# A change to a kernel

A Trainium2 kernel in raw Bass. Each change is traced through the code before it is run; then its result is given, and at the end why.

## The inputs

From the reference program:

~~~python
D_MODEL = 1024
BATCH = 1
SEQ = 512
DEPTH = 2
GRID_W = 64
N_MEM = 256
HEAD_DIM = 64
N_BRANCH = 4
BRANCH_WIDTH = D_MODEL // N_BRANCH
IN_WIDTH = 9 * BRANCH_WIDTH
RET_HEADS = BRANCH_WIDTH // HEAD_DIM
RET_CHUNK = 128
ROPE_THETA = 10000.0
POOL_WINDOWS = (2, 4, 8, 16)
POOL_GROUPS = len(POOL_WINDOWS)
POOL_GROUP_DIM = BRANCH_WIDTH // POOL_GROUPS
NA_HEADS = BRANCH_WIDTH // HEAD_DIM
NA_WIN_ROWS = 8
NA_WIN_COLS = 16
NA_QBLOCK_COLS = 16
NA_KBLOCK_COLS = 2 * NA_QBLOCK_COLS
MEM_HEADS = BRANCH_WIDTH // HEAD_DIM
FF_HIDDEN = -(-8 * D_MODEL // (3 * 256)) * 256
NEG_INF = -1e30
EPS = 1e-6
MEM_LEN = 256
NORM_EPS = 1e-6
BLOCK = 128
SWA_HEADS = 8
SWA_KV_HEADS = 2
SWA_WINDOW = 128
MLA_HEADS = 8
MLA_Q_RANK = 384
MLA_KV_RANK = 256
MLA_NOPE_DIM = 64
MLA_ROPE_DIM = 32
MLA_V_DIM = 64
A_Q = SWA_HEADS * HEAD_DIM
A_KV = SWA_KV_HEADS * HEAD_DIM
EVEN_IN = A_Q + 2 * A_KV + MLA_Q_RANK + MLA_KV_RANK + MLA_ROPE_DIM
DIL_HEADS = D_MODEL // HEAD_DIM
X_HEADS = 4
def setup_inputs(seed=0):
    out = dict(first_inputs(seed))
    for name, value in second_inputs(seed + 1).items():
        if name != "x":
            out[name + "_2"] = value
    return out
def setup_inputs(seed=0):
    import zlib
    import numpy as np
    out = dict(_drawn_inputs(seed))
    spreads = {}
    factors = {'norm_mem_g': 8.0,
     'ret_norm_g': 6.57,
     'pool_scale': 4.115,
     'na_q_norm_g': 8.0,
     'na_k_norm_g': 8.0,
     'na_rpb': 8.0,
     'mem_q_norm_g': 8.0,
     'mem_k_norm_g': 8.0,
     'norm_ffn_g': 2.91,
     'l0_mix_norm_2': 8.0,
     'l0_sinks_2': 64.0,
     'l0_q_norm_2': 8.0,
     'l0_kv_norm_2': 8.0,
     'l0_x_norm_2': 8.0,
     'l0_mem_norm_2': 8.0,
     'l0_ffn_norm_2': 8.0,
     'l1_mix_norm_2': 8.0,
     'l1_x_norm_2': 8.0,
     'l1_mem_norm_2': 8.0,
     'l1_ffn_norm_2': 25.116,
     'final_norm_2': 7.848}
    for name, (base, spread) in spreads.items():
        noise = np.random.default_rng([zlib.crc32(name.encode()), seed]).standard_normal(out[name].shape)
        drawn = base * np.exp(spread * noise) if base else spread * noise
        out[name] = __import__('jax').numpy.asarray(drawn.astype(out[name].dtype))
    for name, factor in factors.items():
        out[name] = (out[name] * factor).astype(out[name].dtype)
    return out
~~~

## The kernel

This version passes the check below. Parts that the changes do not touch are left out, as marked.

~~~python
from contextlib import ExitStack, contextmanager
import numpy as np
import concourse.bass as bass
from concourse import mybir
F32 = mybir.dt.float32
F32R = mybir.dt.float32r
I32 = mybir.dt.int32
ACT = mybir.ActivationFunctionType
ALU = mybir.AluOpType
AX_X = mybir.AxisListType.X
P = 128
D = 1024
# ... lines 13 to 15 left out
KT = D // P
# ... lines 17 to 29 left out
RW, RA, RD = 4, 4, 2
RR = 2
COLS = {}
def _columns():
    at = 0
# ... lines 35 to 39 left out
    for name, n in (("b0_mix", 8), ("b0_qn", 3), ("b0_kvn", 2), ("b0_x", 8), ("b0_mem", 8), ("b0_ffn", 8),
                    ("b0_sink", 8), ("b1_mix", 8), ("b1_x", 8), ("b1_mem", 8), ("b1_ffn", 8), ("final", 8),
# ... lines 42 to 62 left out
CREDIT = {"pd_done": RD, "sq_used": 2, "acc_part": 2, "qk_full": 2, "e_full": 0, "pv_done": 2}
SAME = {"wsplit": "cdone", "sx_full": "acc_part", "hi_full": "split_full", "sq_full": "sq_used", "mrg_full": "mrg"}
class Counts:
# ... lines 66 to 70 left out
    def take(self, name):
        i = self.n.get(name, 0)
        self.n[name] = i + 1
        return i
    def at(self, name, i):
        return i + 1 + CREDIT.get(name, 0) + self.loop.get(SAME.get(name, name), 0)
    def last(self, name):
        return self.at(name, self.n.get(name, 0) - 1)
    def bank(self, i):
        return i % RA, i // RA + 2 + self.loop.get("banks", 0)
# ... lines 81 to 83 left out
    def repeat(self, eng, times, per):
# ... lines 85 to 87 left out
        with eng.Fori(0, times) as i:
            for name, k in per.items():
                self.loop[name] = old.get(name, 0) + i * k
            self.loop["banks"] = old.get("banks", 0) + i * (per.get("pa_done", 0) // RA)
            assert per.get("pa_done", 0) % RA == 0
            yield i
        for name in set(self.n) | set(per):
            went = self.n.get(name, 0) - first.get(name, 0)
            assert went == per.get(name, 0), (name, went, per.get(name, 0))
            self.n[name] = first.get(name, 0) + went * times
        for name in self.given:
            self.given[name] += (self.given[name] - given.get(name, 0)) * (times - 1)
# ... lines 100 to 102 left out
        self.ins, self.order = ins, order
    def then_inc(self, sem, by):
        self.ins.then_inc(sem, by)
        self.order.last, self.order.item = sem, None
        self.order.count(sem)
    def release(self, pa_done, i):
        self.ins.then_inc(pa_done[i % RA], 1)
        self.order.last, self.order.item = pa_done[i % RA], i
class InOrder:
    def __init__(self, eng, counts, nc):
        self.eng, self.counts, self.last, self.item = eng, counts, None, None
        self.vector, self.scalar = nc.vector, nc.scalar
    def count(self, sem):
        given = self.counts.given
        given[sem.name] = given.get(sem.name, 0) + 1
    def give(self, sem):
        self.eng.sem_inc(sem, 1)
        self.count(sem)
    def wait(self):
        if self.last and self.item is not None:
            self.eng.wait_ge(self.last, self.counts.bank(self.item)[1])
        elif self.last:
            c, name = self.counts, self.last.name
            self.eng.wait_ge(self.last, c.given[name] + CREDIT.get(name, 0) + c.loop.get(SAME.get(name, name), 0))
# ... lines 127 to 129 left out
    def tensor_tensor(self, *args):
        self.wait()
        return Signalled(self.vector.tensor_tensor(*args), self)
# ... lines 133 to 291 left out
def schedule(ph, after=()):
    n = len(ph.tiles)
    total = ph.pairs * n
    for s in range(0, total + 4, 2):
        p, a = divmod(s, n)
        if s < total:
            if a == 0:
                todo = ph.prepare(p + 1) if p + 1 < ph.pairs else list(after)
                share = BESIDE.get(len(todo))
# ... lines 301 to 310 left out
def build(nc, dram):
    ctx = ExitStack()
    with ctx:
        def sb(name, shape, dt=F32):
            return ctx.enter_context(nc.sbuf_tensor(name, shape, dt))
        def sem(name):
            return ctx.enter_context(nc.semaphore(name))
        x = sb("x_res", [P, KT, S])
        h_hi, h_lo = sb("h_hi", [P, KT, S], F32R), sb("h_lo", [P, KT, S], F32R)
# ... lines 320 to 329 left out
        pair2 = sb("pair2", [P, 2, S])
# ... lines 331 to 342 left out
        ident, blockones, ones, swap64, swap96 = (mats[:, k] for k in range(5))
# ... lines 344 to 350 left out
        acc = qs[:, 1]
# ... lines 352 to 360 left out
        mean, correction = pair2[:, 0], pair2[:, 1]
# ... lines 362 to 374 left out
        pa = [ctx.enter_context(nc.psum_tensor(f"pa{i}", [P, S], F32)) for i in range(RA)]
        pd = [ctx.enter_context(nc.psum_tensor(f"pd{i}", [P, S], F32)) for i in range(RD)]
        po = [ctx.enter_context(nc.psum_tensor(f"po{i}", [P, S], F32)) for i in range(2)]
# ... lines 378 to 396 left out
        t_full, hi_full, split_full = sem("t_full"), sem("hi_full"), sem("split_full")
# ... lines 398 to 410 left out
        sx_full = sem("sx_full")
        acc_part = sem("acc_part")
        acc_used = sem("acc_used")
# ... lines 414 to 445 left out
                    for j in range(RR):
                        sp.wait_ge(wsplit, (i - 1) * RR + j + 1)
                        sp.dma_start(raw[:, j], dram["w"][bass.ds(i * RR + j + ahead, 1)].rearrange("a p n -> (a p) n"))\
                          .then_inc(loaded[j], 16)
            n_front = len(FRONT)
            missing = 24 + 5 * KT - n_front
            for l in range(2):
                begin = l * (LAYER - missing)
                for k, row in enumerate(FRONT):
                    load(begin + k, l * LAYER + row)
                    if l == 0 and k == 1:
                        sp.dma_start(rope[:, 0:2], dram["rope1"]).then_inc(rope_in, 16)
                straight(begin + n_front, (l + 1) * (LAYER - missing), (l + 1) * missing)
            begin = 2 * (LAYER - missing)
            for k, row in enumerate(SECOND):
                if isinstance(row, int):
                    load(begin + k, 2 * LAYER + row)
                else:
                    load_halves(begin + k, 2 * LAYER + row[0], row[1])
            straight(begin + len(SECOND), NLOADED, 2 * missing + 3)
        @block.gpsimd
        def _(pool):
            def split(i, j, first):
                pool.wait_ge(loaded[j % RR], (i * (RW // RR) + j // RR + 1) * 16)
                if not first:
                    pool.wait_ge(cdone, (i - 1) * RW + j + 1)
                pool.sem_inc(turn, 1)
                for at in (0, 512):
                    half = slice(at, at + 512)
                    ins = nc.gpsimd.tensor_scalar(w_hi[:, j, half], raw[:, j % RR, half], 1.0, 1.0, ALU.mult, ALU.mult)
                ins.then_inc(rounded, 1)
                pool.wait_ge(rounded, i * RW + j + 1)
                for at in range(0, 1024, 256):
                    part = slice(at, at + 256)
                    ins = nc.gpsimd.tensor_tensor(w_lo[:, j, part], raw[:, j % RR, part], w_hi[:, j, part].bitcast(F32),
                                                  ALU.subtract)
                ins.then_inc(wsplit, 1)
            for j in range(RW):
                split(0, j, True)
            with pool.Fori(1, NLOADED // RW) as i:
                for j in range(RW):
                    split(i, j, False)
            for j in range(NLOADED % RW):
                split(NLOADED // RW, j, False)
        @block.tensor
        def _(pe):
            n = Counts()
            mm = nc.tensor.matmul
            def next_chunk():
                c = n.take("cdone")
                pe.wait_ge(wsplit, n.at("wsplit", c))
                return c % RW
            def bank_a():
                i = n.take("pa_done")
                wait_read(pe, n, i - RA)
                return pa[i % RA]
            def bank_d():
                i = n.take("pd_done")
                pe.wait_ge(pd_done, n.free("pd_done", i, RD))
                return pd[i % RD]
            def products(out, weights, acts, first=True, last=True, hold=None, waits=None):
                k_n = len(weights)
                for k in range(k_n):
                    if waits:
                        waits(k)
                    if hold and k == k_n - 1:
                        hold()
                    (wh, wl), (ah, al) = weights[k], acts[k]
                    for e, (a, b) in enumerate(((wh, ah), (wh, al), (wl, ah))):
                        ins = mm(out, a, b, start=(first and k == 0 and e == 0),
                                 stop=(last and k == k_n - 1 and e == 2))
                return ins
            def w_tile(slot, k, wide=P, base=0):
                a = base + k * wide
                return w_hi[:, slot, a:a + wide], w_lo[:, slot, a:a + wide]
            H = (h_hi, h_lo)
            B = (b_hi, b_lo)
            MN = (mn_hi, mn_lo)
            EARLY = (mne_hi, mne_lo)
            def act_tile(src, k, cols=slice(None)):
# ... lines 526 to 536 stand in the diff
                    i = n.take("sq_used")
                    pe.wait_ge(sq_full, n.at("sq_full", i))
                    mm(bank[:, 0:width], mat, sq[:, i % 2, 0:width], start=(k == 0), stop=(k == k_n - 1))\
                        .then_inc(sq_used, 1)
            def wait_splits():
                pe.wait_ge(split_full, n.last("split_full"))
            def prepared():
                for name in ("split_full", "acc_part"):
                    n.take(name)
            def stream_norm(final=False):
# ... lines 547 to 562 stand in the diff
                wait_read(pe, n, n.qs_item[i])
                n.take("pd_full")
                mm(bank[:, :], mat, qs[:, i], start=True, stop=True).then_inc(pd_full, 1)
                return n.take("qk_full")
            n.qs_item = [0, 0]
            n.qs_n = 0
            n.ready = {}
            n.vm_item = {}
            n.cross_items = []
            n.latents = {}
            def note_qs():
                n.qs_item[n.qs_n % 2] = n.n["pa_done"] - 1
                n.qs_n += 1
            def piece(ph, p, what):
                if what in ("Cq", "Ck"):
                    linear(bank_a()).then_inc(cdone, 1)
                    if ph.kind == "cross":
                        n.cross_items = n.cross_items[-7:] + [n.n["pa_done"] - 1]
                    elif ph.kind not in ("na", "mem"):
                        note_qs()
                elif what in ("Km", "Vm"):
                    bank = bank_a()
                    if (what, p) == ("Km", 0):
                        pe.wait_ge(split_full, n.last("split_full"))
                    linear(bank, MN, width=MEM).then_inc(cdone, 1)
                    n.vm_item[p] = n.n["pa_done"] - 1 if what == "Vm" else n.vm_item.get(p)
                elif what == "Tm":
                    bank = bank_a()
                    n.take("pa_full")
                    wait_read(pe, n, n.vm_item[p])
                    for i in range(MT):
                        ins = nc.tensor.transpose(bank[:, P * i:P * i + P],
                                                  turned[:, MEM * p + P * i:MEM * p + P * i + P], ident)
                    ins.then_inc(pa_full, 1)
                elif what in ("D", "X", "Dl"):
                    pass
                elif what in ("Cp", "Z"):
                    linear(bank_a()).then_inc(cdone, 1)
                elif what == "Cv":
                    linear(bank_a()).then_inc(cdone, 1)
                    n.vt_item = n.n["pa_done"] - 1
                elif what == "Mn":
                    for _ in range(KT // 2):
                        n.take("split_full")
                    n.early = n.last("split_full")
                elif what in ("Ms", "Mk"):
                    pass
                elif what == "M":
                    bank = bank_a()
                    pe.wait_ge(latent_sq_full, 5 + KT)
                    for k in range(KT):
                        ins = mm(bank[:, 0:MEM], ones, mem_early[:, k], start=(k == 0), stop=(k == KT - 1))
                    n.take("pa_full")
                    ins.then_inc(pa_full, 1)
                elif what in ("Kx", "Vx"):
                    bank = bank_a()
                    if (what, p) == ("Kx", 0):
                        pe.wait_ge(split_full, n.early)
                    linear(bank, EARLY, width=MEM).then_inc(cdone, 1)
                    n.vm_item[p] = n.n["pa_done"] - 1 if what == "Vx" else n.vm_item.get(p)
                elif what == "Tx":
                    bank = bank_a()
                    n.take("pa_full")
                    wait_read(pe, n, n.vm_item[p])
                    at = MEM * (p % 2)
                    for i in range(MT):
                        ins = nc.tensor.transpose(bank[:, P * i:P * i + P], turned[:, at + P * i:at + P * i + P], ident)
                    ins.then_inc(pa_full, 1)
                elif what == "Kr":
                    linear(bank_a()).then_inc(cdone, 1)
                    note_qs()
                elif what == "Rr":
                    rot(swap96)
                elif what in ("Qs", "Vs"):
                    pass
                elif what in ("Q", "V"):
                    k_n = 3 if what == "Q" else 2
                    bank = bank_a()
                    pe.wait_ge(latent_sq_full, 5 if what == "Q" else 2)
                    for k in range(k_n):
                        ins = mm(bank[:, :], ones, latent_sq[k], start=(k == 0), stop=(k == k_n - 1))
# ... lines 644 to 650 left out
                elif what == "U":
                    pe.wait_ge(split_full, n.latents["NV"])
                    s = next_chunk()
                    for i in range(ST):
                        bank = bank_a()
                        ins = products(bank[:, :], [(b_hi[:, 6 + k, P * i:P * i + P], b_lo[:, 6 + k, P * i:P * i + P])
                                                    for k in range(2)], [w_tile(s, k, 512) for k in range(2)])
# ... lines 658 to 662 left out
                elif what == "A":
# ... lines 664 to 667 left out
                    ins = linear(bank_a(), B, 4, 0, slot=n.half_slot, w_0=4 * (p % 2))
# ... lines 669 to 686 left out
                elif what == "Cm":
# ... lines 688 to 690 left out
                    for j in range(2):
                        ins = linear(bank_a(), H, 3, 4, slot=s, w_0=3 * j)
# ... lines 693 to 695 left out
                    linear(bank_a(), B, 2, 6, slot=s, w_0=6).then_inc(cdone, 1)
# ... lines 697 to 704 left out
            def run(steps):
                base, two = {}, []
                for what, ph, p, a in steps:
# ... lines 708 to 712 left out
                    if what == "S":
# ... lines 714 to 730 left out
                        mm(bank[:, 0:kn * P], lhs, keys[:, c0:c0 + kn * P], start=True, stop=True)\
# ... lines 732 to 741 left out
                    elif what == "O":
                        g = n.take("pv_done")
                        bank = po[p % 2]
# ... lines 745 to 757 left out
                        for dst, val, prob, k in order:
                            ins = mm(dst, val, prob, start=(k == 0), stop=(k == kn - 1))
# ... lines 760 to 765 left out
            def retention():
                item = {}
                for i in range(2 * ST + 1):
                    if i < 2 * ST:
# ... lines 770 to 772 left out
                        for j in range(2):
# ... lines 774 to 777 left out
                            mm(bank[:, :], kbuf[r, p, P * kt:P * kt + P], qbuf[r, p], start=True, stop=True)\
# ... lines 779 to 781 left out
                    if i >= 1:
# ... lines 783 to 786 left out
                        for j in range(2):
                            n.take("pv_done")
                            a = 512 * p + kt * P + HD * j
                            mm(po[p][HD * j:HD * j + HD, :], vbuf[:, a:a + HD], sm[:, 2 * ((i - 1) % 2) + j],
# ... lines 791 to 799 left out
            def pool_products():
                for m in range(2):
# ... lines 802 to 804 left out
                    for j in range(2):
                        r = slice(HD * j, HD * j + HD)
                        ins = mm(bank[r, :], poolw[r, m], qs[r, m], start=True, stop=True)
                    ins.then_inc(pool_out, 1)
                    n.take("split_full")
            def residual(src, k_n=KT, prepare=False, each=False):
                split = n.last("split_full")
                if not each:
                    pe.wait_ge(split_full, split - 1)
                per = {"cdone": 4, "pd_done": 4}
                if prepare:
                    per.update(split_full=4, acc_part=4)
                with n.repeat(pe, 2, per):
                    for m in range(4):
                        waits = (lambda k: pe.wait_ge(split_full, split - KT + 1 + k)) if each and m == 0 else None
                        linear(bank_d(), src, k_n, hold=lambda: pe.wait_ge(split_full, split), waits=waits)\
# ... lines 821 to 823 left out
            def ffn(last=False, memory_next=False):
                stream_norm()
                for number, g in enumerate(GROUPS):
# ... lines 827 to 844 left out
                    if ends and last:
                        for _ in range(KT):
                            n.take("acc_part")
            def gates():
# ... lines 849 to 855 left out
                for m in range(KT):
                    s = next_chunk()
                    for b in range(4):
                        ins = linear(bank_d(), B, 2, 2 * b, slot=s, w_0=2 * b)
# ... lines 860 to 869 left out
            def memory_root():
                square_sum(KT, ones, MEM)
            def memory(ph):
# ... lines 873 to 876 left out
                split = n.last("split_full")
                item = {}
                n.cross_items.clear()
                for what, m in steps:
# ... lines 881 to 883 left out
                    if (what, m) == ("V", 0):
                        pe.wait_ge(split_full, split)
                    if what == "V":
                        linear(bank_a(), MN, width=MEM).then_inc(cdone, 1)
# ... lines 888 to 896 left out
                    else:
                        linear(bank_a(), MN, width=MEM).then_inc(cdone, 1)
# ... lines 899 to 903 left out
            for l in range(2):
# ... lines 905 to 910 left out
                assert n.n.get("pd_done", 0) % RD == 0
# ... lines 912 to 928 left out
            def half_residual():
                split = n.last("split_full")
                pe.wait_ge(split_full, split - 1)
                for c in range(4):
                    s = next_chunk()
                    for m in range(2):
                        ins = linear(bank_d(), B, 4, 4, slot=s, w_0=4 * m,
                                     hold=lambda: pe.wait_ge(split_full, split))
# ... lines 937 to 956 left out
        def _(act):
# ... lines 958 to 963 left out
            def full_a(by_chunk, sums=False):
# ... lines 965 to 967 left out
                elif sums:
                    for _ in range(sums):
                        k = n.take("summed")
# ... lines 971 to 974 left out
            def take_a(out, fn=ACT.Copy, by_chunk=True, view=None, **kw):
# ... lines 976 to 978 left out
                src = pa[i % RA][:, :] if view is None else view(pa[i % RA])
                f(out, src, fn, **kw).release(pa_done, i)
                return i
            def square(src, width=S):
                i = n.take("sq_used")
                act.wait_ge(sq_used, n.free("sq_used", i, 2))
                f(sq[:, i % 2, 0:width], src, ACT.Square).then_inc(sq_full, 1)
            def root(out, size, width=S, k_n=1):
                i = full_a(False, k_n)
                f(out, pa[i % RA][:, 0:width], ACT.Ln, bias=epst[:, 0:1], scale=1.0 / size).release(pa_done, i)
# ... lines 989 to 991 left out
            def hi(dst, src, scale=1.0):
                n.take("split_full")
                f(dst, src, ACT.Copy, scale=scale).then_inc(hi_full, 1)
            def hi_t(dst, width=S):
                g = n.take("t_full")
                act.wait_ge(t_full, n.at("t_full", g))
                hi(dst, t[:, g % 2, 0:width])
            def exact_root(out, i, width=S, kept=mean, size=D):
                f(kept[:, 0:width], pa[i % RA][:, 0:width], ACT.Identity, bias=epst[:, 0:1], scale=1.0 / size)\
                    .release(pa_done, i)
                wait_read(act, n, i)
                chain(f(out, kept[:, 0:width], ACT.Ln))
                n.take("rs_full")
                f(out, out, ACT.Exp, scale=-0.5).then_inc(rs_full, 1)
            def memory_root(rm):
# ... lines 1007 to 1010 left out
                if n.n.get("qk_full"):
# ... lines 1012 to 1018 left out
            def stream_norm():
                i = n.take("pa_done")
                act.wait_ge(acc_used, n.at("acc_used", n.take("acc_used")))
                root_and_square(rx[:, :], pair2[:, 1], pa[i % RA][:, :], 1.0 / D)
            def tile_of(buf, m):
                return buf[:, m] if isinstance(m, int) else buf[:, bass.ds(m, 1)].rearrange("p a n -> p (a n)")
            def prepare(m, name=None):
                i = n.take("acc_part")
# ... lines 1027 to 1029 left out
                act.wait_ge(acc_part, n.free("acc_part", i, 2))
                f(pair2[:, i % 2], x[:, m], ACT.Square).then_inc(sx_full, 1)
# ... lines 1032 to 1046 left out
            def head_root(user, width=S):
# ... lines 1048 to 1052 left out
                root_and_square(pair2[:, g % 2, 0:width], head_mean[g % 2][:, 0:width], pa[i % RA][:, 0:width], 1.0 / HD,
# ... lines 1054 to 1057 left out
            def piece(ph, p, what):
                if what in ("Cq", "Ck"):
                    scale = {"dil": 0.125, "swa": 0.125}.get(ph.kind, 1.0) if what == "Cq" else 1.0
# ... lines 1061 to 1139 left out
                elif what == "Cm":
# ... lines 1141 to 1150 left out
                    order.give(kcopy)
# ... lines 1152 to 1156 left out
            def run(steps):
                banks = 0
                for what, ph, p, a in steps:
# ... lines 1160 to 1170 left out
                    if what == "S":
                        if (p, a) == (0, 0):
                            n.first_pv, n.first_m = n.n.get("pv_done", 0), n.n.get("e_full", 0)
# ... lines 1174 to 1176 left out
                        src = pd[banks % RD][:, 0:kn * P] if bare else pr[:, g % 5, 0:kn * P]
                        banks += 1
                        ins = f(pr[:, g % 5, 0:kn * P], src, ACT.Exp, bias=nm[:, g % 4:g % 4 + 1],
# ... lines 1180 to 1190 left out
                    elif what == "O":
                        o = n.take("pv_done")
                        if a == tiles - 1:
                            act.wait_ge(pv_done, n.at("pv_done", o))
                            if ph.kind == "na":
                                hi(by_column_group(b_hi[:, ph.out + p]),
                                   po[p % 2][:, :].rearrange("p (g r c) -> p g r c", r=ROWS, c=GC))
                            else:
                                hi(b_hi[:, ph.out + p], po[p % 2][:, :])
# ... lines 1200 to 1216 left out
            def beside_ret(what, p):
                if what in ("Z", "X"):
                    piece(RET, p, what)
                elif what == "Es":
                    act.wait_ge(pv_done, n.at("pv_done", n.ret_end[p]))
                    square(po[p][:, :])
# ... lines 1223 to 1265 left out
            def gates(l):
# ... lines 1267 to 1278 left out
                for m in range(KT):
# ... lines 1280 to 1286 left out
                    hi(m_hi[:, m], po[m % 2][:, :])
# ... lines 1288 to 1306 left out
            def load(dst, src, s):
                act.dma_start(dst, src).then_inc(s, 16)
# ... lines 1309 to 1376 left out
                half_residual(f"b{l}_ffn")
                ffn(None if l else "b1_mix")
            load(tabs[:], dram["tabs"][:, 0:512], aux_in[5])
            cross_and_ffn(0)
            stream_norm()
            attention(Phase("dil", 8, 0))
            load_mem("mem2")
            residual(True, "b1_x")
            cross_and_ffn(1)
            stream_norm()
            for k in range(KT):
                act.wait_ge(t_full, n.at("t_full", n.take("t_full")))
                act.dma_start(dram["out"][k], mrg[:, k]).then_inc(out_in, 16)
            act.wait_ge(out_in, 16 * KT)
        @block.vector
        def _(dve):
            n = Counts()
            v = InOrder(dve, n, nc)
            def chain(ins):
                ins.then_inc(dc, 1)
                dve.wait_ge(dc, n.at("dc", n.take("dc")))
            def full_d(by_chunk):
                i = n.take("pd_done")
                if by_chunk:
                    dve.wait_ge(cdone, n.last("cdone"))
                else:
                    dve.wait_ge(pd_full, n.at("pd_full", n.take("pd_full")))
                return i
            def to_t(make, width=S):
                g = n.take("t_full")
                make(t[:, g % 2, 0:width]).then_inc(t_full, 1)
                return g
            def lo(dst, src, hi_tile):
                g = n.take("split_full")
                dve.wait_ge(hi_full, n.at("hi_full", g))
                v.tensor_tensor(dst, src, hi_tile.bitcast(F32), ALU.subtract).then_inc(split_full, 1)
            def lo_t(k, g, dst=None, width=S):
                d_lo, d_hi = dst or (b_lo, b_hi)
                lo(d_lo[:, k], t[:, g % 2, 0:width], d_hi[:, k])
            def wait_root():
                dve.wait_ge(rs_full, n.at("rs_full", n.take("rs_full")))
            def scaled(out, src, gain, r):
                return v.scalar_tensor_tensor(out, src, gain, r, ALU.mult, ALU.mult)
            def exact_root(r, width=S, kept=mean, step=correction, end=None):
                wait_root()
                a, c = kept[:, 0:width], step[:, 0:width]
                chain(v.scalar_tensor_tensor(c, r, -0.5, a, ALU.mult, ALU.mult))
                chain(v.tensor_tensor(c, c, r, ALU.mult))
                ins = v.scalar_tensor_tensor(r, c, 1.5, r, ALU.add, ALU.mult)
                if end:
                    ins.then_inc(end, 1)
                else:
                    chain(ins)
            def memory_root(rm):
                exact_root(rm, MEM, end=rm_full)
            def memory_norm(name):
                dve.wait_ge(aux_in[6], 16 * (n.take("mem_in") + 1))
                for k in range(KT):
                    g = n.take("split_full")
                    dve.wait_ge(hi_full, n.at("hi_full", g))
                    v.scalar_tensor_tensor(mn_lo[:, k], mraw[:, k], col(name, k), mn_hi[:, k].bitcast(F32), ALU.mult,
                                           ALU.subtract).then_inc(split_full, 1)
            def of_memory(dst, rm):
                n.take("cdone")
                dve.wait_ge(cdone, n.last("cdone"))
                i = n.take("pa_done")
                v.tensor_tensor(dst, pa[i % RA][:, 0:MEM], rm, ALU.mult).release(pa_done, i)
            def stream_norm():
                i = n.take("pa_done")
                n.take("acc_used")
                wait_root()
                v.scalar_tensor_tensor(pair2[:, 0], pa[i % RA][:, :], -0.5 / D, pair2[:, 1], ALU.mult, ALU.mult)\
                    .release(pa_done, i)
                chain(v.scalar_tensor_tensor(rx[:, :], pair2[:, 0], 1.5, rx[:, :], ALU.add, ALU.mult))
            def clear_sum():
                chain(v.memset(po[0][:, :], D * EPS / P))
            def prepare(m, name, split=True):
                if split:
                    g = n.take("split_full")
                    dve.wait_ge(hi_full, n.at("hi_full", g))
# ... lines 1457 to 1466 stand in the diff
                i = n.take("pa_done")
                n.take("late")
                v.tensor_tensor(dst, pa[i % RA][:, :], rx[:, :], ALU.mult).then_inc(late, 1)
            def rooted(dst, grouped=False, scale=None):
                n.take("cdone")
                dve.wait_ge(cdone, n.last("cdone"))
                i = n.take("pa_done")
                src, root = pa[i % RA][:, :], rx[:, :]
                if grouped:
                    src, root = by_column_group(src), by_column_group(root)
                    dst = dst.rearrange("p (g r c) -> p g r c", r=ROWS, c=GC)
                if scale is None:
                    ins = v.tensor_tensor(dst, src, root, ALU.mult)
                else:
                    ins = v.scalar_tensor_tensor(dst, src, scale, root, ALU.mult, ALU.mult)
                ins.release(pa_done, i)
            def roped(out, rows, tables, width=S, with_root=True, parts=pair2):
                n.take("qk_full")
                q = n.take("roped") % 2
                wait_read(dve, n, n.qs_item[q])
                v.tensor_tensor(parts[:, 0], qs[:, q], rope[:, tables], ALU.mult).then_inc(dc, 1)
                c = n.at("dc", n.take("dc"))
                i = full_d(False)
                v.tensor_tensor(parts[:, 1], pd[i % RD][:, :], rope[:, tables + 1], ALU.mult).then_inc(pd_done, 1)
                dve.wait_ge(dc, c)
                dve.wait_ge(pd_done, n.at("pd_done", i))
                if not with_root:
                    return v.tensor_tensor(out, parts[rows, 0], parts[rows, 1], ALU.add)
                chain(v.tensor_tensor(parts[rows, 0], parts[rows, 0], parts[rows, 1], ALU.add))
                return v.tensor_tensor(out, parts[rows, 0], rx[rows, :], ALU.mult)
            n.qs_item = [0, 0]
            n.qs_n = 0
            def note_a(k=1, is_qs=False):
                for _ in range(k):
                    n.take("pa_done")
                if is_qs:
                    n.qs_item[n.qs_n % 2] = n.n["pa_done"] - 1
                    n.qs_n += 1
            def head_normed(out, gain, width=S):
                n.take("qk_full")
                g, i = n.take("root"), n.take("pa_done")
                wait_root()
                chain(scaled(out, out, gain, pair2[:, g % 2, 0:width]))
                better_root(i, g, width)
                v.scalar_tensor_tensor(out, rope[:, 3, 0:width], 1.5, out, ALU.subtract, ALU.mult).then_inc(qk_full, 1)
            def better_root(i, g, width=S):
                v.scalar_tensor_tensor(rope[:, 3, 0:width], pa[i % RA][:, 0:width], HD * EPS, head_mean[g % 2][:, 0:width],
                                       ALU.add, ALU.mult).release(pa_done, i)
            def piece(ph, p, what):
                if what in ("Cq", "Ck"):
                    if ph.kind in ("na", "mem"):
                        rooted(qbuf[:, ph.q_slot(p, 0)] if what == "Cq" else kbuf[:, ph.k_slot(p, 0)],
                               ph.kind == "na")
                    elif ph.kind == "cross":
                        rooted(qbuf[:, p], scale=float(P) ** -0.5)
                    else:
                        n.take("cdone")
                        note_a(1, True)
                elif what == "Cv":
                    rooted(turned, ph.kind == "na")
                elif what == "Km":
                    of_memory(kbuf[:, p, 0:MEM], rm_a)
                elif what == "Vm":
                    of_memory(turned[:, MEM * p:MEM * p + MEM], rm_a)
                elif what == "Tm":
                    note_a()
                elif what in ("Dl", "X"):
                    pass
                elif what == "D":
                    decay_table(p)
                elif what == "Cp":
                    for _ in range(2):
                        chain(next(n.pool))
                    rooted(flat(p, 0, S))
                    n.pool_item.append(n.n["pa_done"] - 1)
                elif what == "Tv":
                    note_a(2 if ph.kind == "na" else 1)
                elif what == "Rq":
                    if ph.kind == "mla":
                        roped(qbuf[0:96, ph.q_slot(p, 0)], slice(0, 96), 2, with_root=False).then_inc(qk_full, 1)
                    else:
                        roped(qbuf[:, ph.q_slot(p, 0)], slice(0, P), 0, with_root=ph.kind != "dil",
                              parts=t if ph.kind == "ret" else pair2).then_inc(qk_full, 1)
                elif what == "Rq2":
                    roped(qbuf[0:96, ph.q_slot(p, 1)], slice(0, 96), 2, with_root=False).then_inc(qk_full, 1)
                elif what == "Rk":
                    roped(kbuf[:, ph.k_slot(p, 0)], slice(0, P), 0, with_root=ph.kind != "dil",
                          parts=t if ph.kind == "ret" else pair2).then_inc(qk_full, 1)
# ... lines 1555 to 1614 left out
                elif what == "A":
# ... lines 1616 to 1621 left out
                    v.tensor_tensor(x[:, p], x[:, p], pa[i % RA][:, :], ALU.add).release(pa_done, i)
# ... lines 1623 to 1634 left out
            def run(steps):
                gs = {}
                for what, ph, p, a in steps:
# ... lines 1638 to 1642 left out
                    if what == "S":
                        g = gs[ph.kind, p, a] = n.take("m_full")
                        d = full_d(False)
                        src = pd[d % RD][:, 0:w]
# ... lines 1647 to 1656 left out
                        if ph.kind in ("mem", "cross"):
                            v.tensor_reduce(m, src, AX_X, ALU.max, negate=True).then_inc(m_full, 1)
                        else:
                            least = nsink[:, p + 4 * j:p + 4 * j + 1] if ph.kind == "swa" else 3.0e38
                            v.tensor_tensor_reduce(dst, src, bias, -1.0, least, ALU.add, ALU.min, m)\
                                .then_inc(pd_done, 1)
                            dve.wait_ge(pd_done, n.at("pd_done", d))
                            v.give(m_full)
                    elif what == "N":
# ... lines 1666 to 1668 left out
                        if ph.kind in ("mem", "cross"):
                            v.give(pd_done)
                        if ph.kind == "swa":
                            chain(v.tensor_tensor(ls[:, one], ls[:, one], es[:, one], ALU.add))
# ... lines 1673 to 1677 left out
                    elif what == "O":
                        o = n.take("pv_done")
                        if a == len(ph.tiles) - 1:
                            mine, high, low = po[p % 2][:, :], b_hi[:, ph.out + p], b_lo[:, ph.out + p]
# ... lines 1682 to 1717 left out
            def beside_ret(l, what, p):
# ... lines 1719 to 1727 left out
                elif what == "E":
                    g = n.take("root")
                    r = pair2[:, g % 2]
                    wait_root()
                    chain(scaled(r, po[p][:, :], col(f"a{l}_ret", p), r))
# ... lines 1733 to 1739 left out
            def pool_steps(l):
# ... lines 1741 to 1744 left out
                acc = [kbuf[:, 2:4].rearrange("p a n -> p (a n)"), qbuf[:, 2:4].rearrange("p a n -> p (a n)")]
                low, high = slice(0, HD), slice(HD, P)
                for m in range(2):
                    def run_(dst, a, b, s0, s1, src, rows=slice(0, P)):
                        return v.tensor_tensor(dst[rows, 16 + a:16 + b], src(rows, a + s0, b + s0),
                                               src(rows, a + s1, b + s1), ALU.add)
                    base = lambda rows, a, b: flat(m, a, b, rows)
                    two = lambda rows, a, b: acc[0][rows, 16 + a:16 + b]
                    four = lambda rows, a, b: acc[1][rows, 16 + a:16 + b]
                    wait_read(dve, n, n.pool_item[m])
                    yield run_(acc[0], -7, S + 7, -1, 0, base)
                    if m == 0:
                        yield run_(acc[1], 0, S, -1, 1, two, high)
                    else:
                        yield run_(acc[1], -6, S + 6, -1, 1, two)
                        yield run_(acc[0], -4, S + 4, -2, 2, four)
                        yield run_(acc[1], 0, S, -4, 4, two, high)
                    done = ((low, acc[0]), (high, acc[1]))
                    for rows, src in done:
                        yield v.tensor_tensor(src[rows, 16:16 + S], src[rows, 16:16 + S], count[rows, m], ALU.mult)
                    for rows, src in done:
                        yield v.tensor_tensor(qs[rows, m], src[rows, 16:16 + S], flat(m, 0, S, rows), ALU.subtract)
# ... lines 1767 to 1769 left out
                    v.give(pool_full)
            def pool_parts(l):
                for m in range(2):
# ... lines 1773 to 1779 left out
                    v.give(split_full)
            def xtile(m):
                return x[:, m] if isinstance(m, int) else x[:, bass.ds(m, 1)].rearrange("p a n -> p (a n)")
            def add_x(m, by_chunk=True):
# ... lines 1784 to 1787 left out
                v.tensor_tensor(xtile(m), xtile(m), pd[d % RD][:, :], ALU.add).then_inc(pd_done, 1)
                dve.wait_ge(pd_done, n.at("pd_done", d))
                n.take("x_full")
                v.give(x_full)
            def residual(name=None, split=True):
                if name:
                    clear_sum()
                    for m in range(KT):
                        add_x(m)
                        prepare(m, name, split)
# ... lines 1798 to 1802 left out
            def ffn(next_name, between=None, beside=None):
                stream_norm()
                for number, g in enumerate(GROUPS):
# ... lines 1806 to 1839 left out
                    residual(next_name if number == len(GROUPS) - 1 else None, next_name != "final")
            def gates(l):
# ... lines 1842 to 1847 left out
                for m in range(KT):
# ... lines 1849 to 1851 left out
                    merged = po[m % 2][:, :]
                    for b in range(4):
# ... lines 1854 to 1856 left out
                        if b in (1, 2):
                            chain(v.tensor_tensor(merged, merged, gate[b], ALU.add))
                        elif b == 3:
                            v.tensor_tensor(merged, merged, gate[b], ALU.add).then_inc(mrg_full, 1)
# ... lines 1861 to 1886 left out
            dve.sem_inc(acc_part, 2)
# ... lines 1888 to 1895 left out
            def angles(which):
# ... lines 1897 to 1905 left out
                for is_sin in range(2):
                    yield chain(v.tensor_scalar(mrg[:, 6], mrg[:, 5], 1.0 / two_pi, 0.0 if is_sin else 0.25,
                                                ALU.mult, ALU.add))
                    yield chain(v.tensor_scalar(mrg[:, 6], mrg[:, 6], magic, None, ALU.add))
                    yield chain(v.tensor_scalar(mrg[:, 6], mrg[:, 6], magic, None, ALU.subtract))
                    yield chain(v.scalar_tensor_tensor(mrg[:, 7], mrg[:, 6], -c1, mrg[:, 5], ALU.mult, ALU.add))
                    yield chain(v.scalar_tensor_tensor(mrg[:, 7], mrg[:, 6], -c2, mrg[:, 7], ALU.mult, ALU.add))
                    yield chain(v.scalar_tensor_tensor(mrg[:, 7], mrg[:, 6], -c3, mrg[:, 7], ALU.mult, ALU.add))
                    yield chain(v.tensor_scalar(mrg[:, 7], mrg[:, 7], 0.0 if is_sin else float(np.pi / 2), 3.1415925,
                                                ALU.add, ALU.min))
# ... lines 1916 to 1973 left out
            def cross_and_ffn(l):
# ... lines 1975 to 1978 left out
                ffn("final" if l else "b1_mix")
# ... lines 1980 to 1988 left out
            for k in range(KT):
                n.take("t_full")
                scaled(mrg[:, k], x[:, k], col("final", k), rx[:, :]).then_inc(t_full, 1)
# ... lines 1992 to 2000 left out
    out, at = [], 0
# ... lines 2002 to 2010 left out
def _stream(a):
    zero = np.zeros((P, 1024), np.float32)
    out = []
    for l in range(2):
        rq, rk, rv, rg, pv, nq, nk, nv, mq = (_chunks(w) for w in np.split(a["w_in"][l], 9, axis=1))
        mk, mv = (_chunks(w) for w in np.split(a["w_mem_kv"][l], 2, axis=1))
# ... lines 2017 to 2027 left out
    def cross(l):
        k, v = np.split(a[f"l{l}_w_xkv_2"], 2, axis=1)
# ... lines 2030 to 2056 left out
    wq, wk, wv = np.split(a["l1_w_qkv_2"], 3, axis=1)
# ... lines 2058 to 2063 left out
def _params(a):
# ... lines 2065 to 2083 left out
    put("final", a["final_norm_2"])
# ... lines 2085 to 2154 left out
~~~

## The check

Each version is built for the chip and then run in the instruction-level simulator with its race detector on. The run must end, and the outputs must be finite and agree with the reference within bounds. A version can fail by a data race, a semaphore race, a deadlock, NaN or inf, wrong values, a read of memory that it has not written, or a refusal by the build. The simulator fills memory that was never written with NaN and refuses most reads of bytes that still belong to an earlier tile. The race detector takes semaphore waits and drains, with what follows from them, as order. Queue order serves between TensorE's matmuls and transposes, except in the row-tile case below; on another engine it does not order a compute instruction's write after an earlier compute instruction's read, whatever the distance. It also counts as data races, when nothing orders them, two engines on one PSUM bank and 32-partition quadrant, reads included; two matmuls from different row tiles of one tiling mode into one bank and quadrant; and two Pool instructions in which different Q7 cores both read or both write the same 16 partitions, the cores being counted from each operand's start partition. A wait on an engine's compute instruction covers its earlier compute instructions. Most reads of SBUF or PSUM bytes last written under another tensor's name are refused, padding included.

## Change 1, to the kernel above

~~~diff
--- before.py
+++ after.py
@@ -526,11 +526,16 @@
                 return src[0][:, k, cols], src[1][:, k, cols]
             def linear(bank, src=H, k_n=KT, k_0=0, width=S, slot=None, w_0=0, hold=None, waits=None):
                 s = next_chunk() if slot is None else slot
-                if n.norm_ends:
-                    hold, n.norm_ends = n.norm_ends, None
-                return products(bank[:, 0:width], [w_tile(s, w_0 + k) for k in range(k_n)],
-                                [act_tile(src, k_0 + k) for k in range(k_n)], hold=hold, waits=waits)
-            n.norm_ends = None
+                split, n.late_split = n.late_split, None
+                if split:
+                    def waits(k):
+                        pe.wait_ge(split_full, split - (k_n - 1 - k))
+                ins = products(bank[:, 0:width], [w_tile(s, w_0 + k) for k in range(k_n)],
+                               [act_tile(src, k_0 + k) for k in range(k_n)], hold=hold, waits=waits)
+                if split:
+                    n.sum_up()
+                return ins
+            n.late_split = None
             def square_sum(k_n, mat, width=S):
                 bank = bank_a()
                 for k in range(k_n):
@@ -547,16 +552,17 @@
                 n.take("acc_used")
                 bank = bank_a()
                 split, summed = n.last("split_full"), n.last("acc_part")
-                def end():
-                    pe.wait_ge(acc_part, summed)
-                    mm(bank[:, :], ones, acc, start=True, stop=True).then_inc(acc_used, 1)
-                    if not final:
-                        pe.wait_ge(split_full, split)
+                last = n.n["acc_part"] - 1
+                squared = n.at("sx_full", last)
+                def sum_up():
+                    pe.wait_ge(acc_part, summed - 1)
+                    mm(bank[:, :], ones, acc, start=True, stop=False)
+                    pe.wait_ge(sx_full, squared)
+                    mm(bank[:, :], ones, pair2[:, last % 2], start=False, stop=True).then_inc(acc_used, 1)
                 if final:
-                    end()
+                    sum_up()
                 else:
-                    pe.wait_ge(split_full, split - 1)
-                    n.norm_ends = end
+                    n.late_split, n.sum_up = split, sum_up
             def rot(mat):
                 i = n.take("roped") % 2
                 bank = bank_d()
@@ -1457,10 +1463,12 @@
                     v.scalar_tensor_tensor(h_lo[:, m], x[:, m], col(name, m), h_hi[:, m].bitcast(F32), ALU.mult,
                                            ALU.subtract).then_inc(split_full, 1)
                 i = n.take("acc_part")
+                if m == KT - 1:
+                    return v.give(acc_part)
                 dve.wait_ge(sx_full, n.at("sx_full", i))
-                if m == KT - 1 and n.n.get("acc_used"):
+                if m == KT - 2 and n.n.get("acc_used"):
                     dve.wait_ge(acc_used, n.last("acc_used"))
-                v.tensor_tensor(acc if m == KT - 1 else po[0][:, :], po[0][:, :], pair2[:, i % 2], ALU.add)\
+                v.tensor_tensor(acc if m == KT - 2 else po[0][:, :], po[0][:, :], pair2[:, i % 2], ALU.add)\
                     .then_inc(acc_part, 1)
             def late_a(dst):
                 dve.wait_ge(cdone, n.last("cdone"))
~~~

### Trace

1. Hunks in order.
   - `linear`: `norm_ends` is replaced by `late_split`. The first product after a norm waits on `split_full` per k, and `sum_up` is issued after the product.
   - PE `stream_norm`: the column sum becomes two matmuls into one `pa` bank. One takes `acc` after `acc_part` reaches `summed - 1`, the other takes `pair2[:, last % 2]` after `sx_full`.
   - DVE `prepare`: tile 7 only gives `acc_part`. Tile 6 now writes `acc`, which is `qs[:, 1]`, and tile 6 carries the `acc_used` wait.

2. Do the new waits in `linear` name the right tiles? For k_n = 8 the value is `split - (7 - k)`.
   - k=0 waits for `split-7`, k=3 for `split-4`, k=7 for `split`.
   - DVE increments `split_full` once per `prepare(m, name)`, after writing `h_lo[:, m]`, and that write follows a wait on `hi_full`. `residual(name)` runs m=0..7 with `add_x(m); prepare(m, name, split)`, so the increments are consecutive.
   - PE counts four per trip over two trips in `residual`, which is also eight.
   - Reaching `split-7` therefore shows both halves of tile 0. The opening preparation and the DVE half residual are left out. The old code already tied `split` to tile 7.
   - On the printed path the mapping is exact.

3. Is `waits` called before each use? `products` calls `waits(k)` before the three matmuls of k, so each k has its own wait. `def waits` rebinds the parameter, and its closure holds `k_n` and `split`. A caller's `hold` is now kept where it used to be replaced, and the printed callers with a hold run well after a norm. `late_split` is set to None at once, so later calls are unaffected. The name is sound.

4. Numbers for the first norm, with acc_part items 0 to 7.
   - `CREDIT` gives `acc_part` 2, matched by `dve.sem_inc(acc_part, 2)`. `summed` is 7+1+2 = 10.
   - PE waits for 9, which is item 6 (6+1+2), the add that writes `acc`.
   - `last` = 7, slot 7 % 2 = 1, and `squared` = 8. ACT increments `sx_full` once per item, so 8 is the square of tile 7 in `pair2[:, 1]`.
   - Second norm: items 8 to 15, `summed` 18, wait 17, `last` 15, slot 1, `squared` 16.
   - Every later norm adds eight, so the slot stays 1. `repeat` adds 4·2 to the count, and its loop terms belong to the loop body.

5. Can the bare `give` at tile 7 arrive before item 6's increment and make 9 come early? `give` is a sequencer increment, and the Trainium skill's PSUM page warns that such an increment does not signal completion of earlier engine work.
   - Tile 6's add ends with `.then_inc(acc_part, 1)` through `Signalled`, so `order.last` is `acc_part`.
   - The next `v` call, the `h_lo` write in `prepare(7)` or, in a residual, the `v.tensor_tensor` in `add_x(7)`, calls `self.wait()`, which waits for `given + 2`, that is, for tile 6's increment (9 at the first norm).
   - Only afterwards does `prepare(7)` reach `v.give(acc_part)`, also with split False.
   - The increments are ordered, so 9 can only mean item 6.

6. Does `give` spoil the tracker? It raises `given["acc_part"]` to match the real increment and leaves `last` alone. At that point `last` names the split increment or an `add_x` semaphore, whose counts are unchanged. No wait is left one short or one too high.

7. Arithmetic of the sum. `clear_sum` seeds `po[0]` with D·EPS/P. Tiles 0..5 accumulate in `po[0]`, tile 6 writes `acc = po[0] + pair2[:, 0]`, and tile 7 remains in `pair2[:, 1]`. The matmuls use `start=True, stop=False`, then `start=False, stop=True`, in one bank with the same columns. The first clears and overwrites, the second adds. The bank is taken before the product's bank, so no other group opens in it. The total equals the old one.

8. Does anything overwrite `pair2[:, 1]` before PE reads it? DVE no longer consumes it, and its `acc_part` credit is given early.
   - ACT may write slot 1 for item 9 once `acc_part` shows item 7, which is no proof of PE's read. ACT's `stream_norm` stands between, though, waiting for `acc_used`, which hangs on the second matmul.
   - `root_and_square` takes `pair2[:, 1]` as an output and is behind that same wait.
   - DVE's `stream_norm` waits for `rs_full` first. `roped` and the head roots come after it.
   - `correction` is also `pair2[:, 1]`, written in the memory root's `exact_root`. Where that root falls between a preparation and its norm is in left-out lines, so it remains a risk, not a finding.

9. Is `acc` safe one tile earlier? At tile 6 DVE waits for the last `acc_used`, covering the previous sum. `add_x(6)` has also passed PE's `cdone` for a residual chunk, and a wait on PE covers its earlier reads of `qs`. For `po[0]`, PE's wait for item 6 covers DVE's last access, since tile 7 no longer touches it.

10. DVE no longer waits for ACT's square of `x[:, 7]`. Is the next write of `x[:, 7]` ordered after that read? DVE's `stream_norm` waits for `rs_full`, raised by a later ACT instruction, which covers the square. The final norm only reads x. This closes.

11. Can moving the sum behind the product deadlock? The product needs weights, splits and bank i+1, whose release belongs to item i-3, older than this norm. None needs `acc_used`. `sum_up` needs item 6 and the square. The square waits for item 5's `acc_part`, which DVE gives without PE's sum. `cdone` is attached to the instruction returned by `products`, so it may fire before the sum, but consumers in `rooted` follow DVE's `stream_norm` and its `rs_full` wait. In the final case `sum_up()` runs at once and has the same sources. No cycle appears.

12. Operands: `ones` and `pair2` are fp32 in SBUF, [128, 128] by [128, 512], as `acc` was, and the output is one full bank. Legal for TensorE.

13. Weighing: values, counts and orders agree on the printed lines. The riskiest new access is PE's read of `pair2[:, 1]` after the early credit. ACT's `acc_used` wait in `stream_norm` closes it against the next writer. The residual doubt is the left-out placement of the memory root and the opening splits. The forecast is that the version passes.

Verdict before the run: it passes the check (chance of passing: 77 in 100).

### Result

The version passed the check. It also gave the right result on a Trainium2 chip.

## Why change 1 passed

A near version read memory that it had not written, or went out of bounds:

~~~text
RuntimeError: Attempt to read data for sbuf tensor h_hi (id: 7) accessed memory that's uninitialized
~~~

From that version to this one:

~~~diff
--- before.py
+++ after.py
@@ -530,6 +530,5 @@
                 if split:
                     def waits(k):
-                        if k >= k_n - 3:
-                            pe.wait_ge(split_full, split - (k_n - 1 - k))
+                        pe.wait_ge(split_full, split - (k_n - 1 - k))
                 ins = products(bank[:, 0:width], [w_tile(s, w_0 + k) for k in range(k_n)],
                                [act_tile(src, k_0 + k) for k in range(k_n)], hold=hold, waits=waits)
~~~

The change removes `pe.wait_ge(split_full, split - 1)` from `stream_norm` and moves the column sum behind the first product. After the opening preparation, the only guards left on the normalised tiles are the waits inside `linear`. `products` calls `waits(k)` before the three matmuls of k, and `pe.wait_ge(split_full, split - (k_n - 1 - k))` gives `split-7` for k=0 up to `split` for k=7. DVE raises `split_full` after the `h_lo` write, which itself follows its wait on `hi_full`, so each value covers both halves of its tile.

The near version kept this wait only under `if k >= k_n - 3`, that is for k=5, 6 and 7. After the opening preparation, tiles 0 to 4 were then read with only the `wsplit` and bank waits ahead, and neither speaks for the activations. The message reports an uninitialized read of `h_hi`. It names no tile or instruction; likely it is a matmul with k below 5 in the first product after the opening preparation. The rule against such a read comes from the message and the stated check.

The moved sum holds too. In a residual, `summed - 1` is reached only by item 6's add, because `add_x(7)` waits on it through `InOrder.wait` before the `give`; the lines of the opening preparation are left out. `sx_full` at `squared` covers the square in `pair2[:, 1]`, and on the printed norm path ACT's `acc_used` wait in `stream_norm` precedes its reuse.

The trace in hindsight. The forecast was right. Steps 2 and 3 decided it: eight waits, `split-7` to `split`, each called before its own tile's matmuls, the very guard the near version lacks for five tiles. Recounted: `summed` 10, wait 9, `squared` 8, slot 1; second norm 18, 17, 16, slot 1; bank i+1 against item i-3. Step 2 leaned on the opening preparation and half residual, step 8 on the placement of the memory root, and step 11 on the body of `free`, all left out. The pass, with no race and no deadlock reported, settles these doubts for the simulated program; the correct chip output agrees but alone proves no ordering.

To carry over. When one wait before a product is split into waits per contraction tile, count that every k, the first ones included, waits before its matmul for the increment that follows that tile's last write. Where a final add is replaced by a bare credit, check that the preceding add's increment is waited for first and that the buffer's new reader is awaited before reuse.
